# A change to a kernel

A Trainium2 kernel in Tile. Each change is traced through the code before it is run; then its result is given, and at the end why.

## The inputs

From the reference program:

~~~python
D_MODEL = 1024
BATCH = 1
SEQ = 1024
DEPTH = 1
DEC_BATCH = 8
DEC_SEQ = 4
PAST_LEN = 256
PAGE_SIZE = 128
SB_HEADS = 8
SB_HEAD_DIM = D_MODEL // 16
SB_DIM = SB_HEADS * SB_HEAD_DIM
SB_Q_BLOCK = 128
SB_BIAS_LO = -7.0
SB_BIAS_HI = -5.0
GDN_HEADS = 4
GDN_HEAD_DIM = D_MODEL // 8
GDN_DIM = GDN_HEADS * GDN_HEAD_DIM
CONV_WIDTH = 4
CONV_DIM = 3 * GDN_DIM
GDN_CHUNK = 64
D_FF = 4 * D_MODEL
NORM_EPS = 1e-6
L2_EPS = 1e-6
IN_SPLITS = (SB_DIM, SB_DIM, SB_DIM, CONV_DIM, GDN_DIM, GDN_HEADS, GDN_HEADS, D_MODEL, D_MODEL)
IN_DIM = sum(IN_SPLITS)
kernel_name = "stickbreak_gdn_parallel_hybrid_step"
F32 = jnp.float32
~~~

The reference program's inputs, by name, type and shape:

~~~text
x_prompt: float32 [1, 1024, 1024]
x_sample: float32 [8, 4, 1024]
cache_k: float32 [1, 20, 128, 8, 64]
cache_v: float32 [1, 20, 128, 8, 64]
page_table: int32 [8, 2]
state_conv: float32 [1, 8, 3, 1536]
state_ssm: float32 [1, 8, 4, 128, 128]
norm_mix_w: float32 [1, 1024]
w_in: float32 [1, 1024, 5640]
sb_bias: float32 [1, 8]
conv_w: float32 [1, 4, 1536]
a_log: float32 [1, 4]
dt_bias: float32 [1, 4]
gdn_norm_w: float32 [1, 128]
w_pa: float32 [1, 512, 1024]
w_pb: float32 [1, 512, 1024]
w_o: float32 [1, 1024, 1024]
norm_mlp_w: float32 [1, 1024]
w_up: float32 [1, 1024, 4096]
w_down: float32 [1, 4096, 1024]
norm_final_w: float32 [1024]
~~~

## The kernel

This version passes the check below. Parts that the changes do not touch are left out, as marked.

~~~python
# ... lines 1 to 4 stand in the diff
from concourse.masks import make_identity
from concourse._compat import with_exitstack
F32 = mybir.dt.float32
F32R = mybir.dt.float32r
I32 = mybir.dt.int32
I64 = mybir.dt.int64
AF = mybir.ActivationFunctionType
ALU = mybir.AluOpType
AX = mybir.AxisListType
PSUM = bass.MemoryType.PSUM
DRAM = bass.MemoryType.DRAM
P = 128
D = 1024
NP = 1024
NS = 32
T = NP + NS
# ... lines 21 to 24 left out
KT = D // P
FF = 4096
# ... lines 27 to 29 left out
NC = NP // P
EPS = 1e-6
L2_EPS = 1e-6
@with_exitstack
def hybrid_step(ctx, tc, x_prompt, x_sample, cache_k, cache_v, page_table, state_conv, state_ssm,
                norm_mix_w, w_in, sb_bias, conv_w, a_log, dt_bias, gdn_norm_w, w_pa, w_pb, w_o,
                norm_mlp_w, w_up, w_down, norm_final_w,
                y_prompt, y_sample, nk_prompt, nv_prompt, nk_sample, nv_sample,
                ncv_prompt, ncv_sample, nss_prompt, nss_sample, dbg=None):
    nc = tc.nc
    V, S_, G, PE, SY = nc.vector, nc.scalar, nc.gpsimd, nc.tensor, nc.sync
    def pool(name, bufs=1, stack=ctx, side=None, space=None):
        kw = {} if space is None else {"space": space}
        if side is not None:
            kw["side"] = side
        return stack.enter_context(tc.tile_pool(name=name, bufs=bufs, reuse_waits="tile", **kw))
# ... lines 46 to 51 stand in the diff
    psd = pool("psd", 2, space=PSUM)
    psf = pool("psf", 2, space=PSUM)
    psg = pool("psg", 2, space=PSUM)
    pst = pool("pst", 2, space=PSUM)
    def stage(wp, name):
        return wp.tile([P, 8 * P + 16], F32, tag="wst", name=name, bufs=1)[:, 0:8 * P].rearrange("p (k c) -> p k c", k=8)
    def dtile(name, f=False):
        if f:
            return psf.tile([P, 512], F32, tag="f", name=name)
        return psd.tile([P, 512], F32, tag="d", name=name)
    def gtile(name):
        return psg.tile([P, 512], F32, tag="g", name=name)
    def ttile(name):
        return pst.tile([P, 512], F32, tag="t", name=name)
    gctx = ExitStack()
    uc = pool("uc", stack=gctx, side="right")
    gw = pool("gw", stack=gctx, side="right")
    sctx = ExitStack()
    sp = pool("sp", 2, stack=sctx, side="right")
# ... lines 71 to 75 left out
    nc.scalar.dma_start(vrow[64:65, :], gdn_norm_w)
    nc.scalar.dma_start(vrow[65:73, :], norm_final_w.rearrange("(k p) -> k p", p=P))
    winv = w_in[0].rearrange("(k p) n -> p k n", p=P)
    xns, w0s = [], []
    for t in range(9):
        xn = sp.tile([P, D], F32, tag="xn", name=f"xn{t}", bufs=7)
        n = P if t < 8 else NS
        SY.dma_start(xn[:n], x_prompt[0, t * P:(t + 1) * P, :] if t < 8 else x_sample.rearrange("s t d -> (s t) d"))
        xns.append(xn)
        if t == 1:
            SY.dma_start(nmb, norm_mix_w.to_broadcast([P, D]))
        if t in (1, 3, 5):
            wp = wpool if t == 1 else gw if t == 5 else sp
            st = stage(wp, f"ws_u0{t}")
            col = {1: 2048, 3: 1536, 5: 2560}[t]
            SY.dma_start(st, winv[:, :, col:col + P])
# ... lines 92 to 97 stand in the diff
    V.memset(powc[:, 0:1], -0.5)
    V.memset(powc[:, 1:2], 0.5)
    def tr(out, in_, k=P):
        return PE.transpose(out, in_, ident[:k, :k])
    def rpow(out, in_, which, n):
        G.tensor_tensor(out, in_, powc[: out.shape[0], which:which + 1].to_broadcast([out.shape[0], n]), op=ALU.pow)
    wq = [None]
    def load_w(src, name, wp=wpool, st=None):
        nk = 8 if st is not None else src.shape[1]
        if st is None:
            st = stage(wp, f"ws_{name}")
            stv = st if nk == 8 else st.rearrange("p a b -> p (a b)").rearrange("p (k c) -> p k c", k=nk)
            wq[0] = SY.dma_start(stv, src)
        hi = wp.tile([P, 8, P], F32R, tag="wh", name=f"wh_{name}")
        lo = wp.tile([P, 8, P], F32R, tag="wl", name=f"wl_{name}")
        with tc.high_priority():
            S_.activation(hi, st, AF.Copy)
            V.tensor_tensor(lo, st, hi.bitcast(F32), op=ALU.subtract)
# ... lines 116 to 125 left out
    def spill(name):
        if dbg is not None and name in dbg:
            return dbg[name]
        return dr.tile([KT, P, T], F32, name=name)
# ... lines 130 to 161 left out
    xctx = ExitStack()
    zctx = ExitStack()
    zp = pool("zp", stack=zctx)
    xp = pool("xp", stack=xctx)
# ... lines 166 to 169 left out
    fk = pool("fk", stack=xctx)
    w0 = []
    for t in range(9):
# ... lines 173 to 176 left out
        S_.activation(junk[:n], xn[:n], AF.Square, accum_out=sst_[:n, t:t + 1])
# ... lines 178 to 182 left out
        for hf in range(2):
# ... lines 184 to 189 left out
            S_.activation(xh_, pv[:, :, :n], AF.Copy)
            V.tensor_tensor(xlc[cc][:, hf * 4:hf * 4 + 4, co:co + n], pv[:, :, :n], xh_.bitcast(F32), op=ALU.subtract)
        if t in (1, 3, 5):
            w0.append(load_w(None, f"u0{t}", gw if t == 5 else wpool, w0s[t // 2]))
# ... lines 194 to 199 left out
    sctx.close()
    def proj(jobs, f=False, wp=wpool, ws=None):
        if ws is None:
            ws = [load_w(winv[:, :, col:col + P], name, wp) for col, name, _ in jobs]
        for c, (o, n) in enumerate(CX):
# ... lines 205 to 210 left out
    def fetch_w(col):
        ahead_w[col] = stage(wpool, f"ws_c{col}")
        SY.dma_start(ahead_w[col], winv[:, :, col:col + P])
    def proj_steps(col, name, evac, done, next_col=None):
        ws = []
        def step(c, o, n):
            if not ws:
                if col not in ahead_w:
                    fetch_w(col)
                ws.append(load_w(None, name, st=ahead_w[col]))
# ... lines 221 to 229 left out
        return [lambda c=c, o=o, n=n: step(c, o, n) for c, (o, n) in enumerate(CX)]
    gk = pool("gk", stack=gctx, side="right")
# ... lines 232 to 237 left out
    G.affine_select(triu, triu, pattern=[[1, P]], compare_op=ALU.is_ge, fill=0.0, base=0, channel_multiplier=-1)
# ... lines 239 to 259 left out
        S_.activation(ax, ax, AF.Exp, scale=-1.0)
        S_.activation(ax, ax, AF.Ln, bias=1.0)
# ... lines 262 to 265 left out
    def decays():
# ... lines 267 to 273 left out
        V.tensor_tensor(wab[:, :, 32:40], wabr, wab[:, :, 0:8].bitcast(F32), op=ALU.subtract)
        for c, (o, n) in enumerate(CX):
# ... lines 276 to 304 left out
        V.tensor_tensor(egcf, eglf, cgf, op=ALU.subtract)
# ... lines 306 to 311 left out
        SY.dma_start(cg_d.rearrange("h c p -> c h p"), cgT)
    def conv_job(i, name):
        up = uc.tile([P, NP + 3], F32, tag="up", name=f"up{name}", bufs=2)
        V.memset(up[:, 0:3], 0.0)
        cv = uc.tile([P, NP + 8], F32, tag="cv", name=f"cv{name}", bufs=3)[:, 0:NP]
        def evac(c, o, n, pt):
            if c < 3:
                S_.activation(up[:, 3 + o:3 + o + n], pt[:, :n], AF.Copy)
                return
            m = NP - o
            S_.activation(up[:, 3 + o:3 + NP], pt[:, :m], AF.Copy)
            V.tensor_copy(us[:, i, :, 3:7], pt[:, m:n].rearrange("p (s t) -> p s t", s=8))
            V.tensor_scalar(cv, up[:, 0:NP], cwv(0, i), None, op0=ALU.mult)
            for j in range(1, 4):
                V.scalar_tensor_tensor(cv, up[:, j:j + NP], cwv(j, i), cv, op0=ALU.mult, op1=ALU.add)
            G.tensor_copy(cvs[:, i, 24:27], up[:, NP:NP + 3])
# ... lines 328 to 334 stand in the diff
                S_.activation(z, z, AF.Silu)
                G.tensor_copy(zs[:, h, :], z[:, NP:T])
                SY.dma_start(z_d[h], z[:, 0:NP])
        return 3072 + h * P, f"z{h}", evac
    def tr8(src, name, mk=ttile):
        ts_ = []
        for hf in range(2):
            pt = mk(f"t8_{name}_{hf}")
            for c in range(4):
                tr(pt[:, c * P:(c + 1) * P], src[:, (hf * 4 + c) * P:(hf * 4 + c + 1) * P])
            ts_.append(pt)
        return ts_
    def c8(ap):
        return ap.rearrange("p (c f) -> p c f", f=P)
    def gdn_head(h):
        (jk, kT), (jq, qT), (jv, vT) = conv_job(4 + h, f"k{h}"), conv_job(h, f"q{h}"), conv_job(8 + h, f"v{h}")
# ... lines 351 to 360 left out
        for i, (src, tag) in enumerate(((kT, "ms"), (qT, "tv"))):
            sq = gk.tile([P, NP], F32, tag=tag, name=f"sq{i}{h}")
            S_.activation(sq, src, AF.Square)
# ... lines 364 to 373 left out
        for a in range(4):
            rs = slice(32 * a, 32 * a + 32)
# ... lines 376 to 383 left out
        s1 = gk.tile([P, NC], F32, tag="s1", name=f"s1{h}", bufs=2)
        s2 = gk.tile([P, NC], F32, tag="s2", name=f"s2{h}", bufs=2)
        s3 = gk.tile([P, NC], F32, tag="s3", name=f"s3{h}", bufs=2)
        V.tensor_tensor(s1, rk, beta[:, :, h], op=ALU.mult)
# ... lines 388 to 393 left out
        for c in range(NC):
            sl = slice(c * P, (c + 1) * P)
            S_.activation(E1[:, sl], E1[:, sl], AF.Abs, bias=ncg[:, c, h:h + 1])
        S_.activation(E1, E1, AF.Exp, scale=-1.0)
        G.affine_select(c8(E2), c8(E1), pattern=[[0, NC], [1, P]], compare_op=ALU.is_ge, fill=0.0, base=0,
                        channel_multiplier=-1)
        G.affine_select(c8(E1), c8(E1), pattern=[[0, NC], [-1, P]], compare_op=ALU.is_gt, fill=0.0, base=0,
                        channel_multiplier=1)
        for c0 in range(0, NC, 2):
            pt = ttile(f"kk{h}_{c0}")
            for c in (c0, c0 + 1):
                sl = slice(c * P, (c + 1) * P)
# ... lines 406 to 408 left out
            for c in (c0, c0 + 1):
                sl = slice(c * P, (c + 1) * P)
# ... lines 411 to 414 left out
        for hf, pt in enumerate(tr8(kT, f"k{h}")):
            S_.activation(kn[:, hf * 512:(hf + 1) * 512], pt, AF.Copy)
# ... lines 417 to 423 left out
        G.memset(tv, 0.0)
        G.affine_select(tv, tv, pattern=[[1, 32], [-1, 32]], compare_op=ALU.not_equal, fill=1.0, base=0,
                        channel_multiplier=0)
        for k in range(31):
# ... lines 428 to 432 left out
            V.tensor_tensor(tv[:, k + 1:32, 0:k + 1], tv[:, k + 1:32, 0:k + 1], o3, op=ALU.subtract)
        SY.dma_start(tv_d[h].rearrange("b c i j -> (b c) (i j)"), tv.rearrange("s i j -> s (i j)"))
        t32 = gk.tile([P, NP], F32, tag="t32", name=f"t32{h}")
        G.memset(t32, 0.0)
# ... lines 437 to 440 left out
        for hf, pt in enumerate(tr8(vT, f"v{h}")):
            V.tensor_tensor(c8(vb[:, hf * 512:(hf + 1) * 512]), c8(pt),
                            s1[:, hf * 4:hf * 4 + 4].unsqueeze(2).to_broadcast([P, 4, P]), op=ALU.mult)
# ... lines 444 to 446 left out
        V.tensor_tensor(qe, qT, qe, op=ALU.mult)
# ... lines 448 to 450 left out
        cs_ = [slice(c * P, (c + 1) * P) for c in range(NC)]
        xf = gk.tile([P, NC, 32], F32, tag="tv", name=f"xf{h}")
        p1, p2 = gtile(f"l1{h}").rearrange("p (c f) -> p c f", f=64), gtile(f"l2{h}").rearrange("p (c f) -> p c f", f=64)
        halves = [(slice(64 * a, 64 * a + 32), slice(64 * a + 32, 64 * a + 64)) for a in range(2)]
# ... lines 455 to 457 left out
        for ra, rb in halves:
            S_.activation(xf[ra], p1[ra, :, 0:32], AF.Copy)
# ... lines 460 to 477 left out
        for r in range(2):
            S_.activation(every(x2, r), both(p3, r), AF.Copy)
# ... lines 480 to 483 left out
        for hf in range(2):
            hs = slice(hf * 512, (hf + 1) * 512)
            p5 = gtile(f"wt{h}_{hf}")
            for i in range(4):
                c = hf * 4 + i
                kb = gk.tile([P, P], F32, tag="kb", name=f"kb{h}_{c}", bufs=2)
                V.tensor_scalar(kb, kn[:, cs_[c]], s3[:, c:c + 1], None, op0=ALU.mult)
                PE.matmul(p5[:, i * P:(i + 1) * P], lhsT=kb, rhs=U[:, cs_[c]], start=True, stop=True)
            S_.activation(nw[:, hs], p5, AF.Copy, scale=-1.0)
# ... lines 493 to 495 left out
        for c in range(NC):
            sl = slice(c * P, (c + 1) * P)
# ... lines 498 to 504 left out
            S_.activation(yv, p6[:, 0:P], AF.Copy)
# ... lines 506 to 516 left out
            S_.activation(on[:, sl], p7[:, 0:P], AF.Copy)
            S_.activation(jk_, p7[:, 0:P], AF.Square, accum_out=f_[:, c:c + 1])
# ... lines 519 to 522 left out
        V.tensor_tensor(f_, f_, rq2, op=ALU.mult)
        V.tensor_scalar(f_, f_, 1.0 / P, EPS, op0=ALU.mult, op1=ALU.add)
        V.reciprocal(f_, f_)
        V.tensor_tensor(f_, f_, rq2, op=ALU.mult)
        rpow(f_, f_, 1, NC)
        for c in range(NC):
            sl = slice(c * P, (c + 1) * P)
            V.tensor_scalar(on[:, sl], on[:, sl], f_[:, c:c + 1], None, op0=ALU.mult)
        for hf, pt in enumerate(tr8(on, f"o{h}", gtile)):
            sl = slice(hf * 512, hf * 512 + 512)
# ... lines 533 to 536 left out
    gctx.close()
    bctx = ExitStack()
    bk = pool("bk", stack=bctx, side="right")
# ... lines 540 to 542 left out
    G.iota(rowi, pattern=[[0, 16]], base=0, channel_multiplier=1)
    V.tensor_scalar(idx, idx, P, None, op0=ALU.mult)
    V.tensor_tensor(idx, idx, rowi, op=ALU.add)
# ... lines 546 to 548 left out
    def keys(s):
        kg = bk.tile([P, 2, 512], F32, tag="kg", name=f"kg{s}", bufs=2)
        for pg in range(2):
            G.indirect_dma_start(kg[:, pg, :], None, ckf, bass.IndirectOffsetOnAxis(ap=idx[:, 2 * s + pg:2 * s + pg + 1], axis=0))
        kt = bk.tile([P, 4, 260], F32, tag="kts", name=f"kts{s}", bufs=4)
        for p2 in range(2):
# ... lines 555 to 558 left out
            S_.activation(kt[:, 2 * p2:2 * p2 + 2, 0:256], pt.rearrange("p (a f) -> p a f", a=2), AF.Copy)
        kts_[s] = kt
    def values(s):
        vgs[s] = bk.tile([P, 2, 512], F32, tag="vg", name=f"vg{s}", bufs=4)
        for pg in range(2):
            G.indirect_dma_start(vgs[s][:, pg, :], None, cvf, bass.IndirectOffsetOnAxis(ap=idxv[:, 2 * s + pg:2 * s + pg + 1], axis=0))
# ... lines 565 to 567 left out
    def values_at(mark, ss):
        with tc.issue_after(mark.ins):
# ... lines 570 to 572 left out
    dctx = ExitStack()
    dk = pool("dk", stack=dctx, side="right")
    blkf = blk.rearrange("p b t -> p (b t)")
    V.memset(blk, 1.0)
    G.affine_select(blk, blk, pattern=[[-4, 32], [0, 4]], compare_op=ALU.is_ge, fill=0.0, base=0, channel_multiplier=1)
    G.affine_select(blk, blk, pattern=[[4, 32], [0, 4]], compare_op=ALU.is_ge, fill=0.0, base=3, channel_multiplier=-1)
    G.affine_select(ublk, blkf, pattern=[[1, P]], compare_op=ALU.is_ge, fill=0.0, base=0, channel_multiplier=-1)
    G.affine_select(lblk, blkf, pattern=[[-1, P]], compare_op=ALU.is_gt, fill=0.0, base=0, channel_multiplier=1)
# ... lines 581 to 583 left out
    G.affine_select(ms8, ms8, pattern=[[1, NSEQ], [-1, NSEQ], [0, 4]], compare_op=ALU.not_equal, fill=1.0, base=0,
# ... lines 585 to 598 left out
    G.tensor_copy(cvs[:, :, 0:24].rearrange("p i (s j) -> p i s j", s=8), us[:, :, :, 4:7])
    for b in range(3):
# ... lines 601 to 604 left out
        S_.activation(cvo, pt[0:27, :], AF.Copy)
        bs = slice(b * 512, (b + 1) * 512)
# ... lines 607 to 612 left out
    for i, src in enumerate((qd, kd, vd)):
        tr(ptn[:, i * P:(i + 1) * P], src)
    qkv = dk.tile([P, 3 * P], F32, name="dqkv")
    S_.activation(qkv, ptn[:, 0:3 * P], AF.Copy)
# ... lines 617 to 620 left out
    V.tensor_reduce(dss, sq2, axis=AX.X, op=ALU.add)
    V.tensor_scalar(dss, dss, L2_EPS, None, op0=ALU.add)
# ... lines 623 to 635 left out
    V.tensor_scalar(gb, ones, dg_, None, op0=ALU.mult)
# ... lines 637 to 646 left out
    V.tensor_scalar(dE, pcd[:, 0:P], dcg[:, 0:1], None, op0=ALU.subtract)
    S_.activation(dE, dE, AF.Abs)
    S_.activation(dE, dE, AF.Exp, scale=-1.0)
    dE1 = dk.tile([P, P], F32, name="dE1")
    V.tensor_tensor(dE1, dE, lblk, op=ALU.mult)
    V.tensor_tensor(dE, dE, ublk, op=ALU.mult)
# ... lines 653 to 655 left out
    V.tensor_tensor(degc, dcg[:, 1:2], dcg[:, 0:1], op=ALU.subtract)
# ... lines 657 to 660 left out
    V.tensor_tensor(ds1, drk, db_, op=ALU.mult)
    V.tensor_tensor(ds2, drk2, db_, op=ALU.mult)
# ... lines 663 to 675 left out
    for i, i0 in enumerate((4, 0)):
# ... lines 677 to 689 left out
    for it in range(3):
        py = gtile(f"dy{it}")
        PE.matmul(py[:, 0:P], lhsT=dMT, rhs=dy, start=True, stop=True)
        dy = dk.tile([P, P], F32, tag="dyt", name=f"dyt{it}", bufs=2)
        mark = V.tensor_tensor(dy, dr_, py[:, 0:P], op=ALU.subtract)
# ... lines 695 to 702 left out
    S_.activation(dj, don, AF.Square, accum_out=df)
    V.tensor_tensor(df, df, drq2, op=ALU.mult)
    V.tensor_scalar(df, df, 1.0 / P, EPS, op0=ALU.mult, op1=ALU.add)
    V.reciprocal(df, df)
    V.tensor_tensor(df, df, drq2, op=ALU.mult)
    rpow(df, df, 1, 1)
    V.tensor_scalar(don, don, df, None, op0=ALU.mult)
# ... lines 710 to 714 left out
    SY.dma_start(o_d[4:8, :, NP:T].rearrange("h p c -> p h c"), dot)
    dkp = dk.tile([P, P], F32, name="dkp")
    V.tensor_scalar(dkp, knd, degc, None, op0=ALU.mult)
# ... lines 718 to 723 left out
    for hf in range(2):
        pts = [(gtile if h % 2 == 0 else ttile)(f"dst{h}{hf}") for h in range(GH)]
        for h in range(GH):
            hs = slice(32 * h, 32 * h + 32)
            PE.matmul(pts[h], lhsT=dkp[hs, :], rhs=vexp[hs, 4 * hf:4 * hf + 4, :].rearrange("p s v -> p (s v)"),
# ... lines 729 to 733 left out
    dctx.close()
# ... lines 735 to 737 left out
    for p in range(4):
        for nm, col, keep_s in (("q", 0, qsT), ("k", 512, ksT), ("v", 1024, vsT)):
            hi = lo = f = None
            if nm != "q":
                f = fk.tile([P, T], F32, tag="ft", name=f"{nm}f{p}", bufs=NFT)
# ... lines 743 to 746 left out
            def ev(c, o, n, pt, f=f, hi=hi, lo=lo, keep_s=keep_s[:, p, :]):
                m = min(n, NP - o)
                with tc.high_priority():
                    if hi is not None:
                        S_.activation(hi[:, o:o + m], pt[:, :m], AF.Copy)
                    if lo is not None:
                        V.tensor_tensor(lo[:, o:o + m], pt[:, :m], hi[:, o:o + m].bitcast(F32), op=ALU.subtract)
                    if f is not None:
                        S_.activation(f[:, o:o + m], pt[:, :m], AF.Copy)
# ... lines 756 to 758 left out
            if nm != "q":
                nt = fk.tile([P, NP], F32, tag="ft", name=f"nt{nm}{p}", bufs=NFT)
                for hf, pt in enumerate(tr8(f, f"n{nm}{p}", lambda n_: dtile(n_, True))):
                    S_.activation(nt[:, hf * 512:(hf + 1) * 512], pt, AF.Copy)
# ... lines 763 to 766 left out
            if nm == "k":
                lo = f[:, 0:NP]
                V.tensor_tensor(lo, lo, hi.bitcast(F32), op=ALU.subtract)
            if nm != "v":
                for dst, src in zip(q_d if nm == "q" else k_d, (hi.bitcast(F32), lo)):
                    SY.dma_start(dst[p], src)
    brow = bk.tile([P, 1], F32, name="brow")
    t48 = bk.tile([P, 8], F32, name="t48")
    V.tensor_tensor(t48, sbb, m84, op=ALU.mult)
    V.tensor_reduce(brow, t48, axis=AX.X, op=ALU.add)
# ... lines 777 to 785 left out
    V.tensor_tensor(sel, sgrp.unsqueeze(2).to_broadcast([P, 4, 4]), m4.unsqueeze(1).to_broadcast([P, 4, 4]), op=ALU.mult)
    pns = [ttile("pks_n"), ttile("pvs_n")]
    nats = []
    for nm, srcT, pt, dst in (("k", ksT, pns[0], nk_sample), ("v", vsT, pns[1], nv_sample)):
# ... lines 790 to 792 left out
        S_.activation(t_, pt[0:NS, :], AF.Copy)
        SY.dma_start(dst[0].rearrange("s t h d -> (s t) (h d)"), t_)
        nats.append(t_)
# ... lines 796 to 803 left out
    def fetch_head(p, rs, tiles):
        for r in range(2):
            for tl, src in zip(tiles, (q_d[r], k_d[0], k_d[1])):
                SY.dma_start(tl[64 * r:64 * r + 64].bitcast(F32), src[p, rs])
        return tiles
    head0 = fetch_head(0, slice(0, 64), [zp.tile([P, NP], F32R, tag="zz", name="qs0")]
                       + [fk.tile([P, NP], F32R, tag="ft", name=f"{nm}0", bufs=NFT) for nm in ("kh", "kl")])
    for g in range(2):
# ... lines 812 to 834 left out
        V.tensor_tensor(ds_, ds_, dp, op=ALU.mult)
# ... lines 836 to 844 left out
        S_.activation(dw.rearrange("p a b -> p (a b)"), pw[:, 0:2 * P], AF.Copy)
        dwn = bk.tile([32, P], F32, tag="dwn", name=f"dwn{g}")
        S_.activation(dwn, pw[0:32, 2 * P:3 * P], AF.Copy)
        pav = ttile(f"dav{g}")
        for pg in range(3):
            for s4 in range(4):
                rs = slice(32 * s4, 32 * s4 + 32)
# ... lines 852 to 862 left out
    SY.dma_start(o_d[0:4, :, NP:T].rearrange("h p c -> p h c"), osT)
    bctx.close()
    actx = ExitStack()
    ak = pool("ak", 2, stack=actx, side="right")
    LAG = 4
    def attn_load(hh):
        p, a = hh // 2, hh % 2
        rs = slice(64 * a, 64 * a + 64)
        return fetch_head(p, rs, [ak.tile([P, NP], F32R, tag=nm, name=f"{nm}{hh}") for nm in ("qs", "kh", "kl")])
    def scores(blk):
# ... lines 873 to 875 left out
        qsl = slice(i * P, n)
# ... lines 877 to 883 left out
        G.affine_select(s[:, qsl], s[:, qsl], pattern=[[-1, P]], compare_op=ALU.is_gt, fill=0.0, base=0,
                        channel_multiplier=1)
        am = ak.tile([P, NP], F32, tag="am", name=f"am{hh}_{i}", bufs=2)
        G.tensor_scalar(am[:, :n], s[:, :n], -1.0, 1.0, op0=ALU.mult, op1=ALU.add)
# ... lines 888 to 892 left out
    def transposed(blk, s):
        hh, i = blk
        wt = ak.tile([P, NP], F32, tag="wt", name=f"wt{hh}_{i}", bufs=3)
        for b0 in range(0, i + 1, 4):
# ... lines 897 to 900 left out
            S_.activation(wt[:, b0 * P:(b0 + bn) * P], pt[:, :bn * P], AF.Copy)
# ... lines 902 to 907 left out
    def values_of(blk):
# ... lines 909 to 911 left out
        if hh < 6:
# ... lines 913 to 917 left out
            rs = slice(64 * a, 64 * a + 64)
# ... lines 919 to 925 left out
            S_.activation(oTs[hh][:, m, :], po[:, 0:P], AF.Copy)
# ... lines 927 to 934 left out
        for b in range(i + 1):
            for x in range(2):
                rs = slice(64 * x, 64 * x + 64)
                PE.matmul(po[rs, 0:P], lhsT=vn[:, b, rs], rhs=wts[6 + x, i][:, b * P:(b + 1) * P], start=(b == 0), stop=(b == i))
        cs_ = slice(i * P, (i + 1) * P)
        S_.activation(oah3[:, cs_], po[:, 0:P], AF.Copy)
        V.tensor_tensor(oal3[:, cs_], po[:, 0:P], oah3[:, cs_].bitcast(F32), op=ALU.subtract)
# ... lines 942 to 948 left out
        hh, _ = blks[x]
# ... lines 950 to 954 left out
    def stage_b(x, fill):
        ahead = state[min(x + LAG, NB - 1)][1]
        with tc.issue_after(ahead.ins):
            wts[blks[x]], last = transposed(blks[x], state[x][0])
        if x:
            with tc.issue_after(last.ins):
# ... lines 961 to 972 left out
    def gate_steps(j, b):
        gt = fk.tile([P, T], F32, tag="ft", name=f"gt{b}_{j}", bufs=NFT)
# ... lines 975 to 1003 left out
    for x, (j, b) in enumerate(gjobs[11:]):
        for c in range(len(CX)):
            fills.append(lambda j=j, b=b, c=c: gate_step(j, b, c))
            t = 4 * x + c
            if t % 2 == 1 and t >= 3:
                fills.append(lambda t=(t - 3) // 2: residual_step(t))
    pipeline(0, SPLIT, fills)
    ofb0 = zp.tile([P, 4, 256], F32, tag="zz", name="ofb0")
    SY.dma_start(ofb0, o_d[4:8, :, 0:256].rearrange("k p c -> p k c"))
    xctx.close()
    tbctx = ExitStack()
    oa3 = pool("oa3", stack=tbctx)
    oah3 = oa3.tile([P, T], F32R, name="oah3")
    oal3 = oa3.tile([P, T], F32R, name="oal3")
    tbp = pool("tbp", stack=tbctx)
    z2p = pool("z2p", stack=tbctx)
    ofs = oa3.tile([P, NS], F32, name="ofs")
    SY.dma_start(ofs, o_d[3, :, NP:T])
    S_.activation(oah3[:, NP:T], ofs, AF.Copy)
    V.tensor_tensor(oal3[:, NP:T], ofs, oah3[:, NP:T].bitcast(F32), op=ALU.subtract)
    wpav = w_pa[0].rearrange("(k p) n -> p k n", p=P)
    wpbv = w_pb[0].rearrange("(k p) n -> p k n", p=P)
    def dense4(pt, w_, jj, xh_, xl_, n):
        cs_ = slice(jj * P, (jj + 1) * P)
        dense(pt, [w_[0][:, k, cs_] for k in range(4)], [w_[1][:, k, cs_] for k in range(4)], xh_, xl_, n)
# ... lines 1029 to 1034 stand in the diff
        obl[c] = obp.tile([P, 4, CX[c][1]], F32R, name=f"obl{c}")
    for c in range(len(CX)):
        ob_tiles(c)
    for c, (o, n) in enumerate(CX):
        if c == 0:
            st = ofb0
        else:
            if c == 1:
                st = z2p.tile([P, 4, 288], F32, tag="zz", name="ofb1")[:, :, 0:256]
            elif c == 2:
                st = obp.tile([P, 4, 256], F32, name="ofb2")
            else:
                st = z2p.tile([P, 4, 288], F32, tag="zz", name="ofb3")
            mark = SY.dma_start(st, o_d[4:8, :, o:o + n].rearrange("k p c -> p k c"))
        with tc.high_priority():
            S_.activation(obh[c], st, AF.Copy)
            V.tensor_tensor(obl[c], st, obh[c].bitcast(F32), op=ALU.subtract)
# ... lines 1052 to 1055 left out
    def pb_step(j, c, first):
# ... lines 1057 to 1060 left out
        if jp and first:
            with tc.issue_after(mark.ins), tc.issue_after(wq[0].ins):
# ... lines 1063 to 1068 left out
    steps = [lambda j=j, c=c, f=(x == 0): pb_step(j, c, f) for j in range(KT) for x, c in enumerate(range(4))]
# ... lines 1070 to 1072 left out
    for k in range(2):
        st = zp.tile([P, T], F32, tag="zz", name="ofa0") if k == 0 else z2p.tile([P, 4 * 288], F32, tag="zz", name="ofa1")[:, 0:T]
        SY.dma_start(st, o_d[k])
        ofa.append(st)
    obctx.close()
    actx.close()
    oactx = ExitStack()
    oap = pool("oap", stack=oactx)
    woctx = ExitStack()
    wop = pool("wop", 2, stack=woctx, side="right")
    def pad(tp_, words, name):
        G.memset(tp_.tile([P, words], F32, name=name, bufs=1), 0.0)
    pad(wop, 16, "wgap")
    mctx = ExitStack()
    mp = pool("mp", stack=mctx, side="right")
    gaps = ExitStack()
    gap = pool("gap", 2, stack=gaps, side="right")
    oA = [None] * 3 + [(oah3, oal3)]
    for k in range(3):
        oh = oap.tile([P, T], F32R, name=f"oah{k}")
        ol = oap.tile([P, T], F32R, name=f"oal{k}")
        if k == 2:
            st = oap.tile([P, T], F32, name="ofa2")
# ... lines 1096 to 1098 left out
        S_.activation(oh, st, AF.Copy)
        V.tensor_tensor(ol, st, oh.bitcast(F32), op=ALU.subtract)
        oA[k] = (oh, ol)
    HN = T // 2
    QG, GO, HP, MP = (256, 272), (0, 256), 576, 544
    CQ = [(h, g, h * HN + GO[g], QG[g]) for h in range(2) for g in range(2)]
    ks = (3, 0, 1, 2)
    ms_ = []
    for jp in range(4):
        wa = load_w(wpav[:, :, jp * 256:(jp + 1) * 256], f"pa{jp}")
        for jj in range(2):
# ... lines 1110 to 1112 left out
            ga = gap.tile([P, T], F32, tag="ga", name=f"ga{j}")
            SY.dma_start(ga, gA_d[j])
            for c, (h, g, o, n) in reversed(list(enumerate(CQ))):
                pt = dtile(f"pa{j}_{c}", f=(c % 2 == 1))
                cs_ = slice(jj * P, (jj + 1) * P)
                dense(pt, [wa[0][:, k, cs_] for k in ks], [wa[1][:, k, cs_] for k in ks],
                      [oA[k][0][:, o:o + n] for k in ks], [oA[k][1][:, o:o + n] for k in ks], n)
                g_ = ga[:, o:o + n]
                V.tensor_tensor(g_, pt[:, :n], g_, op=ALU.mult)
                V.tensor_tensor(g_, g_, tbs[j][:, o:o + n], op=ALU.add)
                mo = mh[:, h, GO[g]:GO[g] + n]
                S_.activation(mo, g_, AF.Copy)
                V.tensor_tensor(ml_[:, h, GO[g]:GO[g] + n], g_, mo.bitcast(F32), op=ALU.subtract)
            ms_.append((mh, ml_))
    gaps.close()
    oactx.close()
    tbctx.close()
# ... lines 1130 to 1135 stand in the diff
    xg = [None, None]
    xg[0] = pool("xg0", stack=xg_ctx[0])
    kxctx = ExitStack()
    xkp = pool("xkp", 3, stack=kxctx)
    tctx = ExitStack()
    tp = pool("tp", 2, stack=tctx, side="right")
    wov = w_o[0].rearrange("(k p) n -> p k n", p=P)
    wuv = w_up[0].rearrange("(k p) n -> p k n", p=P)
    wdv = w_down[0].rearrange("(k p) n -> p k n", p=P)
    h_d = dr.tile([FF // P, P, T], F32, name="h_d")
    NPU, NPL = 3, 2
    hc_d = dr.tile([FF // P // 2 - NPL, 7, P, HN], F32, name="hc_d")
    def by_group(ap, g):
        return ap.rearrange("p (h n) -> p h n", h=2)[:, :, GO[g]:GO[g] + QG[g]]
    def split(src, hi, lo):
        S_.activation(hi, src, AF.Copy)
        V.tensor_tensor(lo, src, hi.bitcast(F32), op=ALU.subtract)
    def load_8(src, name):
        wh = wop.tile([P, 8, P], F32R, tag="wh", name=f"wh_{name}")
        wl = wop.tile([P, 8, P], F32R, tag="wl", name=f"wl_{name}")
        for q in range(2):
            qs_ = slice(4 * q, 4 * q + 4)
            st = wop.tile([P, 4, P], F32, tag="wst", name=f"ws_{name}{q}")
            SY.dma_start(st, src[:, qs_, :])
# ... lines 1160 to 1164 left out
    def out_proj(g):
        n = QG[g]
        gs = slice(GO[g], GO[g] + n)
        sqa[g] = nrm.tile([P, 2, n], F32, tag="sqa", name=f"sqa{g}")
        for j in range(KT):
            wh, wl = load_8(wov[:, :, j * P:(j + 1) * P], f"wo{g}{j}")
            xr = tp.tile([P, 2, n], F32, tag="xr", name=f"xr{g}{j}", bufs=3)
            SY.dma_start(xr, by_group(xT_d[j], g))
# ... lines 1173 to 1177 left out
            SY.dma_start(by_group(x1_d[j], g), xr)
# ... lines 1179 to 1181 left out
            S_.activation(xks[g, kk][:, q, r], xr, AF.Copy, scale=mlw[:, j:j + 1])
            if j == 0:
                S_.activation(sqa[g], xr, AF.Square)
            else:
                sq = tp.tile([P, 2, n], F32, tag="sq", name=f"sq{g}{j}")
                S_.activation(sq, xr, AF.Square)
                V.tensor_tensor(sqa[g], sqa[g], sq, op=ALU.add)
    Xh, Xl = [[None] * 8, [None] * 8], [[None] * 8, [None] * 8]
    def blocks(g):
        for i in range(8 - g):
            Xh[g][i] = xg[g].tile([P, 4, (256, 288)[g]], F32R, name=f"Xh{g}{i}")[:, :, 0:QG[g]]
            Xl[g][i] = xg[g].tile([P, 4, (256, 288)[g]], F32R, name=f"Xl{g}{i}")[:, :, 0:QG[g]]
    def norm(g):
        n = QG[g]
# ... lines 1196 to 1202 left out
        with tc.high_priority():
            V.tensor_scalar(rs2[:TN], pss[:TN, 0:8], 1.0 / D, EPS, op0=ALU.mult, op1=ALU.add)
            rpow(rs2[:TN], rs2[:TN], 0, 8)
            for h in range(2):
# ... lines 1207 to 1211 left out
                S_.activation(R2[:, h], prb[:, :n], AF.Copy)
        for kk in range(2):
# ... lines 1214 to 1219 left out
            def put(i, src):
                ks_ = slice(2 * kk, 2 * kk + 2)
                split(src, Xh[g][i][:, ks_], Xl[g][i][:, ks_])
# ... lines 1223 to 1227 left out
            V.tensor_tensor(x11, x12, x11, op=ALU.subtract)
            V.tensor_tensor(x12, x22, x12, op=ALU.subtract)
            V.tensor_tensor(x22, x22, x11, op=ALU.subtract)
            V.tensor_tensor(x21, x22, x21, op=ALU.subtract)
            put(2, x22)
            put(3, x12)
            put(4, x11)
            put(5, x21)
    NF = FF // P // 2
    mk4 = [lambda n_: dtile(n_), lambda n_: dtile(n_, True), gtile, ttile]
    bank = [0]
    def next_bank(name):
        bank[0] += 1
        return mk4[bank[0] % 4](name)
    def combos(f, g, t):
        V.tensor_tensor(t[:, 4], t[:, 3], t[:, 0], op=ALU.subtract)
        V.tensor_tensor(t[:, 3], t[:, 6], t[:, 3], op=ALU.subtract)
# ... lines 1245 to 1252 stand in the diff
        rows = (t[:, 0:4:3], t[:, 1:7:5])
        for r in range(2):
            wh, wl = load_8(wuv[:, :, (f + NF * r) * P:(f + NF * r + 1) * P], f"up{f}{r}")
            for h, (i, ii) in enumerate(((0, 1), (7, 6))):
                pt = next_bank(f"pu{f}{g}{r}_{h}")
                dense(pt, wh, wl, [Xh[g][i][:, k] for k in range(4)] + [Xh[g][ii][:, k] for k in range(4)],
                      [Xl[g][i][:, k] for k in range(4)] + [Xl[g][ii][:, k] for k in range(4)], n)
                S_.activation(rows[r][:, h], pt[:, :n], AF.Relu)
            S_.activation(rows[r], rows[r], AF.Square)
            if f < NPL:
                SY.dma_start(by_group(h_d[f + NF * r], g), rows[r])
        if f >= NPL:
            combos(f, g, t)
    def up_weights(f):
        a = wop.tile([P, 8, P], F32, tag="wh", name=f"ua{f}")
        b = wop.tile([P, 8, P], F32, tag="wl", name=f"ub{f}")
        SY.dma_start(a, wuv[:, :, f * P:(f + 1) * P])
        SY.dma_start(b, wuv[:, :, (f + NF) * P:(f + NF + 1) * P])
        s1 = u7b.tile([P, 4, P], F32, tag="us1", name=f"us1{f}")
        out = []
        def put(src):
# ... lines 1274 to 1277 left out
            split(src, hi, lo)
            out.append(([hi[:, k] for k in range(4)], [lo[:, k] for k in range(4)]))
        a11, a12, a21, a22 = a[:, 0:4], a[:, 4:8], b[:, 0:4], b[:, 4:8]
        put(a11)
        put(a12)
        V.tensor_tensor(s1, a21, a22, op=ALU.add)
        V.tensor_tensor(a21, a11, a21, op=ALU.subtract)
        V.tensor_tensor(a11, s1, a11, op=ALU.subtract)
        put(a11)
        put(a21)
        put(s1)
        put(a22)
        V.tensor_tensor(a12, a12, a11, op=ALU.subtract)
        put(a12)
        return out
    def up_products(w7, f, g):
        pts = []
        n = QG[g]
        for i in range(7):
            pt = next_bank(f"pu{f}{g}_{i}")
            dense(pt, w7[i][0], w7[i][1], [Xh[g][i][:, k] for k in range(4)], [Xl[g][i][:, k] for k in range(4)], n)
            pts.append(pt[:, :n])
        p1, p2, p6, p7, p5, p4, p3 = pts
        t = seven(f"t{f}{g}", g)
        u1, u2 = t[:, 2], t[:, 5]
        S_.activation(u1, p1, AF.Copy)
        with tc.high_priority():
            V.tensor_tensor(t[:, 0], p2, u1, op=ALU.add)
            V.tensor_tensor(u1, p6, u1, op=ALU.add)
            V.tensor_tensor(u2, p7, u1, op=ALU.add)
            V.tensor_tensor(u1, p5, u1, op=ALU.add)
# ... lines 1309 to 1322 stand in the diff
    norm(0)
    out_proj(1)
    tctx.close()
    mctx.close()
# ... lines 1327 to 1333 stand in the diff
    for f in range(NPU):
        up_plain(f, 0)
    kxctx.close()
    u7a = pool("u7a", stack=uctx)
    pad(u7a, 16, "agap")
# ... lines 1339 to 1345 stand in the diff
    xg_ctx[1].close()
    woctx.close()
    xg_ctx[0].close()
    nctx.close()
    fctx, mxctx, rwctx = ExitStack(), ExitStack(), ExitStack()
    h2 = pool("h2", 12, stack=fctx)
    w2 = pool("w2", 8, stack=fctx)
    pad(w2, 16, "w2gap")
    fp = pool("fp", stack=fctx)
    acp = pool("acp", stack=mxctx)
    rw = pool("rw", 5, stack=rwctx, side="right")
    wdf = w_down[0].rearrange("(f p) n -> f p n", p=P)
    HJ = KT // 2
    HD2 = D // 2
    hq = [None]
    def split2(tl):
        S_.activation(tl[:, 0], tl[:, 1].bitcast(F32), AF.Copy)
        V.tensor_tensor(tl[:, 1], tl[:, 1].bitcast(F32), tl[:, 0].bitcast(F32), op=ALU.subtract)
    def load_h(src, name, eng=SY):
        tl = h2.tile([P, 2, HP], F32R, tag="h", name=name)[:, :, 0:HN]
        hq[0] = eng.dma_start(tl[:, 1].bitcast(F32), src)
        split2(tl)
        return tl
    PARTS = {"a11": (0, 0), "a12": (1, 0), "a21": (0, 1), "a22": (1, 1)}
    def load_part(q, f, nm, eng=SY):
        r, c = PARTS[nm]
        return eng.dma_start(q[nm], wdf[f + NF * r, :, c * HD2:(c + 1) * HD2])
    def quarters(f):
# ... lines 1374 to 1389 stand in the diff
        return ap[:, h * HN:(h + 1) * HN]
    def targets(i, j):
        if i == 1:
            return half(ys[j], 0)
        if i == 6:
            return half(ys[j], 1)
        if i == 5:
            return half(ys[j + HJ], 0)
        return acc[i, j]
    def combine(i, j):
        def add(out, x):
            V.tensor_tensor(out, out, x, op=ALU.add)
        if i == 1:
            add(half(ys[j], 0), acc[0, j])
        elif i == 2:
            add(acc[2, j], acc[0, j])
        elif i == 3:
            add(acc[3, j], acc[2, j])
            add(half(ys[j + HJ], 0), acc[3, j])
            add(half(ys[j + HJ], 1), acc[3, j])
        elif i == 4:
            add(half(ys[j + HJ], 1), acc[4, j])
            add(acc[2, j], acc[4, j])
            add(half(ys[j], 1), acc[2, j])
    YLOAD = {1: (0, 0), 3: (HJ, 0), 4: (0, 1), 6: (HJ, 1)}
    last_q = [None]
    def queued(load, keep_=True):
        with ExitStack() as st:
            if last_q[0] is not None:
                st.enter_context(tc.issue_after(last_q[0].ins))
            r = load()
        if keep_:
            last_q[0] = r if hasattr(r, "ins") else hq[0]
        return r
    groups = [list(range(2, 6)), list(range(6, 11)), list(range(11, 16))]
    for gi, fs in enumerate(groups):
        qs2 = [quarters(f) for f in fs]
        if gi:
            for q, f in zip(qs2, fs):
                for nm in PARTS:
                    queued(lambda: load_part(q, f, nm), False)
        for i in range(7):
            hs, ws = [None] * len(fs), [None] * len(fs)
            for n, (q, f) in enumerate(zip(qs2, fs)):
                if gi == 0 and i < 3:
                    for nm in (("a11",), ("a12",), ("a21", "a22"))[i]:
                        if i == 0:
                            load_part(q, f, nm, G)
                        else:
# ... lines 1439 to 1459 stand in the diff
                    dst = targets(i, j)[:, ns_]
                    with tc.high_priority():
                        if gi == 0 and i in (0, 2, 3, 4):
                            S_.activation(dst, pt[:, :n], AF.Copy)
                        elif i == 5:
# ... lines 1465 to 1472 stand in the diff
    lp = pool("lp", 3, stack=fctx)
    fl = list(range(NPL)) + list(range(NF, NF + NPL))
    wd = [wlp.tile([P, 2, D], F32R, name=f"wd{f}") for f in fl]
    hid = [[], []]
    for c in range(2):
        for i, f in enumerate(fl):
            cs_ = slice(c * HD2, (c + 1) * HD2)
            st = wlp.tile([P, HD2], F32, tag="wst", name=f"wds{f}_{c}", bufs=3)
            SY.dma_start(st, wdf[f, :, cs_])
            S_.activation(wd[i][:, 0, cs_], st, AF.Copy)
            V.tensor_tensor(wd[i][:, 1, cs_], st, wd[i][:, 0, cs_].bitcast(F32), op=ALU.subtract)
            if c == 0:
                hid[0].append(load_h(half(h_d[f], 0), f"hp{f}_0"))
    pad(wlp, 8, "wlgap")
    hid[1] = [load_h(half(h_d[f], 1), f"hp{f}_1") for f in fl]
    sa = lp.tile([P, T], F32, name="sa", bufs=1)
    sl = lp.tile([P, T], F32, name="sl", bufs=1)
    stages = [[0, 1], [2, 3], [4, 5], [6, 7, 8]]
    bk2 = [lambda n_: dtile(n_), lambda n_: dtile(n_, True)]
    for c, tiles in enumerate(stages):
        _, g, o, q = CQ[c]
        o2 = GO[g]
        for j in range(KT):
            cs_ = slice(j * P, (j + 1) * P)
            pt = bk2[j % 2](f"pv{c}_{j}")
            hs = hid[c // 2]
            dense(pt, [w[:, 0, cs_] for w in wd], [w[:, 1, cs_] for w in wd], [h[:, 0, o2:o2 + q] for h in hs],
                  [h[:, 1, o2:o2 + q] for h in hs], q)
# ... lines 1501 to 1503 left out
            if j == 0:
                S_.activation(sa[:, o:o + q], yv_, AF.Square)
            else:
                sb_ = lp.tile([P, q], F32, tag="sb", name=f"sb{c}_{j}") if j < KT - 1 else sl[:, o:o + q]
                S_.activation(sb_, yv_, AF.Square)
                if j < KT - 1:
                    V.tensor_tensor(sa[:, o:o + q], sa[:, o:o + q], sb_, op=ALU.add)
            S_.activation(yv_, yv_, AF.Copy, scale=vec[:, 65 + j:66 + j])
        with tc.high_priority():
# ... lines 1513 to 1516 left out
            for i, t in enumerate(tiles):
                n = P if t < 8 else NS
                PE.matmul(pf[:n, i:i + 1], lhsT=sa[:, t * P:t * P + n], rhs=ones[:, 0:1], start=True, stop=False)
                PE.matmul(pf[:n, i:i + 1], lhsT=sl[:, t * P:t * P + n], rhs=ones[:, 0:1], start=False, stop=True)
            V.tensor_scalar(fr[:, 0:2], pf[:, 0:2], 1.0 / D, EPS, op0=ALU.mult, op1=ALU.add)
            if m == 3:
                V.tensor_scalar(fr[:NS, 2:3], pf[:NS, 2:3], 1.0 / D, EPS, op0=ALU.mult, op1=ALU.add)
            rpow(fr, fr, 0, 3)
        for i, t in enumerate(tiles):
            n = P if t < 8 else NS
            fo = lp.tile([P, D], F32, tag="fo", name=f"fo{t}")
            for hf in range(2):
                pt = (gtile, ttile)[hf](f"fin{t}_{hf}") if i < 2 else dtile(f"fin{t}_{hf}", hf == 1)
                for j in range(4):
                    tr(pt[:n, j * P:(j + 1) * P], ys[4 * hf + j][:, t * P:t * P + n])
                if hf == 0:
                    S_.activation(fo[:n, 0:512], pt[:n], AF.Copy, scale=fr[:n, i:i + 1])
                else:
# ... lines 1535 to 1540 stand in the diff
_OUTS = [(1, 1024, 1024), (8, 4, 1024), (1, 1, 8, 128, 8, 64), (1, 1, 8, 128, 8, 64), (1, 8, 4, 8, 64), (1, 8, 4, 8, 64),
         (1, 1, 3, 1536), (1, 8, 3, 1536), (1, 1, 4, 128, 128), (1, 8, 4, 128, 128)]
def kernel(**inputs):
    import numpy as _np
    import concourse.bacc as _bacc
    from concourse.bass_utils import run_bass_kernel_spmd as _run
    nc = _bacc.Bacc("TRN2", target_bir_lowering=False, num_devices=1)
    arrays, args = {}, []
    for name in _INS:
        a = _np.ascontiguousarray(inputs[name])
        arrays[f"in_{name}_dram"] = a
        args.append(nc.dram_tensor(f"in_{name}_dram", a.shape, mybir.dt.from_np(a.dtype), kind="ExternalInput").ap())
    for i, shape in enumerate(_OUTS):
        args.append(nc.dram_tensor(f"out_{i}_dram", shape, F32, kind="ExternalOutput").ap())
    with tile.TileContext(nc, schedule_with_timeline_sim=True) as tc:
        hybrid_step(tc, *args)
    r = _run(nc, [arrays], core_ids=[0])
    return tuple(r.results[0][f"out_{i}_dram"] for i in range(len(_OUTS)))
~~~

## The check

Each version is built for the chip and then run in the instruction-level simulator with its race detector on. The run must end, and the outputs must be finite and agree with the reference within bounds. A version can fail by a data race, a semaphore race, a deadlock, NaN or inf, wrong values, a read of memory that it has not written, or a refusal by the build. The simulator fills memory that was never written with NaN and refuses most reads of bytes that still belong to an earlier tile. Tile gives a tile its slot at its first write; tiles of one tag take their slots in the order in which the code first writes them, while other ready work may be reordered; a deadlock over slots is found when the kernel is built.

## Change 1, to the kernel above

~~~diff
--- before.py
+++ after.py
@@ -1,4 +1,4 @@
-from contextlib import ExitStack
+from contextlib import ExitStack, contextmanager, nullcontext
 import concourse.bass as bass
 import concourse.tile as tile
 from concourse import mybir
@@ -46,6 +46,7 @@
     cst = pool("cst")
     wctx = ExitStack()
     wpool = pool("wpool", 2, stack=wctx)
+    wpad = wpool.tile([P, 32], F32, name="wpad", bufs=1)
     kctx = ExitStack()
     keep = pool("keep", stack=kctx)
     dr = ctx.enter_context(tc.tile_pool(name="dr", bufs=1, space=DRAM))
@@ -92,6 +93,7 @@
             w0s.append(st)
     ident = cst.tile([P, P], F32, name="ident")
     make_identity(nc, ident)
+    V.memset(wpad, 0.0)
     ones = cst.tile([P, P], F32, name="ones")
     V.memset(ones, 1.0)
     powc = cst.tile([P, 2], F32, name="powc")
@@ -328,7 +330,7 @@
             S_.activation(cv, cv, AF.Silu)
         return (1536 + i * P, f"u{name}", evac), cv
     def z_job(h):
-        z = zp.tile([P, T + 48], F32, tag="zz", name=f"z{h}")[:, 0:T]
+        z = zp.tile([P, T + 16], F32, tag="zz", name=f"z{h}")[:, 0:T]
         def evac(c, o, n, pt):
             S_.activation(z[:, o:o + n], pt[:, :n], AF.Copy)
             if c == 3:
@@ -1029,6 +1031,7 @@
     tbs = [tbp.tile([P, T], F32, name=f"tb{j}") for j in range(KT)]
     obctx = ExitStack()
     obp = pool("obp", stack=obctx)
+    V.memset(obp.tile([P, 32], F32, name="obpad"), 0.0)
     obh, obl = [None] * 4, [None] * 4
     def ob_tiles(c):
         obh[c] = obp.tile([P, 4, CX[c][1]], F32R, name=f"obh{c}")
@@ -1130,6 +1133,8 @@
     zctx.close()
     kctx.close()
     wctx.close()
+    tlctx = ExitStack()
+    tlp = pool("tlp", stack=tlctx)
     nctx = ExitStack()
     nrm = pool("nrm", stack=nctx)
     xg_ctx = [ExitStack(), ExitStack()]
@@ -1245,8 +1250,11 @@
         V.tensor_tensor(t[:, 2], t[:, 6], t[:, 4], op=ALU.subtract)
         V.tensor_tensor(t[:, 5], t[:, 2], t[:, 1], op=ALU.subtract)
         SY.dma_start(hc_d[f - NPL, :, :, GO[g]:GO[g] + QG[g]].rearrange("i p n -> p i n"), t)
+    sevens = [0]
     def seven(name, g):
-        return up_.tile([P, 7, QG[g]], F32, tag="t", name=name)
+        sevens[0] += 1
+        return (up_, tlp)[sevens[0] % 2 == 0].tile([P, 7 * QG[1] + 8], F32, tag="t", name=name)[:, 0:7 * QG[g]].rearrange(
+            "p (i n) -> p i n", i=7)
     def up_plain(f, g):
         t = seven(f"tp{f}{g}", g)
         n = QG[g]
@@ -1309,14 +1317,18 @@
             V.tensor_tensor(t[:, 6], p5, u2, op=ALU.add)
             V.tensor_tensor(t[:, 1], u2, p4, op=ALU.subtract)
             V.tensor_tensor(t[:, 3], p3, u1, op=ALU.add)
-        rows = (t[:, 0:4:3], t[:, 1:7:5])
-        for r in range(2):
-            S_.activation(rows[r], rows[r], AF.Relu)
-            S_.activation(rows[r], rows[r], AF.Square)
-            if f < NPL:
-                SY.dma_start(by_group(h_d[f + NF * r], g), rows[r])
-        if f >= NPL:
-            combos(f, g, t)
+        def tail():
+            rows = (t[:, 0:4:3], t[:, 1:7:5])
+            for r in range(2):
+                S_.activation(rows[r], rows[r], AF.Relu)
+                S_.activation(rows[r], rows[r], AF.Square)
+                if f < NPL:
+                    SY.dma_start(by_group(h_d[f + NF * r], g), rows[r])
+            if f >= NPL:
+                combos(f, g, t)
+        if (f, g) == (NF - 1, 1):
+            return tail
+        tail()
     out_proj(0)
     pad(wop, 40, "wtop")
     blocks(0)
@@ -1327,7 +1339,7 @@
     uctx = ExitStack()
     xg[1] = pool("xg1", stack=xg_ctx[1], side="right")
     blocks(1)
-    up_ = pool("up_", 2, stack=uctx, side="right")
+    up_ = pool("up_", stack=uctx, side="right")
     pad(up_, 16, "ugap")
     u7b = pool("u7b", stack=uctx, side="right")
     norm(1)
@@ -1339,7 +1351,7 @@
     for f in range(NPU, NF):
         w7 = up_weights(f)
         for g in range(2):
-            up_products(w7, f, g)
+            last_rows = up_products(w7, f, g)
         if f < 2 * NPU:
             up_products(up_weights(f - NPU), f - NPU, 1)
     uctx.close()
@@ -1374,16 +1386,21 @@
         return {nm: rw.tile([P, HD2], F32, tag=nm, name=f"{nm}_{f}") for nm in ("a21", "s1", "a22", "a12", "a11")}
     def weight_part(q, f, i):
         if i == 2:
-            V.tensor_tensor(q["s1"], q["a21"], q["a22"], op=ALU.add)
-            V.tensor_tensor(q["a21"], q["a11"], q["a21"], op=ALU.subtract)
-            V.tensor_tensor(q["a11"], q["s1"], q["a11"], op=ALU.subtract)
+            G.tensor_tensor(q["s1"], q["a21"], q["a22"], op=ALU.add)
+            G.tensor_tensor(q["a21"], q["a11"], q["a21"], op=ALU.subtract)
+            G.tensor_tensor(q["a11"], q["s1"], q["a11"], op=ALU.subtract)
         elif i == 3:
-            V.tensor_tensor(q["a12"], q["a12"], q["a11"], op=ALU.subtract)
+            G.tensor_tensor(q["a12"], q["a12"], q["a11"], op=ALU.subtract)
         src = q[("a11", "a12", "a11", "a21", "s1", "a22", "a12")[i]]
         tl = w2.tile([P, 2, HD2], F32R, tag="w", name=f"w{f}_{i}")
-        S_.activation(tl[:, 0], src, AF.Copy)
-        V.tensor_tensor(tl[:, 1], src, tl[:, 0].bitcast(F32), op=ALU.subtract)
+        first_w.append((S_.activation(tl[:, 0], src, AF.Copy),
+                        V.tensor_tensor(tl[:, 1], src, tl[:, 0].bitcast(F32), op=ALU.subtract)))
         return tl
+    first_w = []
+    @contextmanager
+    def after_first():
+        with tc.issue_after(first_w[3][0].ins), tc.issue_after(first_w[3][1].ins):
+            yield
     ys = [None] * KT
     acc = {}
     def half(ap, h):
@@ -1439,21 +1456,29 @@
                             queued(lambda: load_part(q, f, nm))
             for n, f in enumerate(fs):
                 ld = lambda: load_h(hc_d[f - NPL, i], f"hc{f}_{i}", G if gi == 0 and i == 0 else SY)
-                hs[n] = queued(ld) if gi == 0 and i else ld()
+                with after_first() if (gi, i) == (0, 1) else nullcontext():
+                    hs[n] = queued(ld) if gi == 0 and i else ld()
             with tc.high_priority() if gi == i == 0 else ExitStack():
                 ws = [weight_part(q, f, i) for q, f in zip(qs2, fs)]
+            if gi == i == 0:
+                with after_first():
+                    last_rows()
             if gi == 0 and i == 0:
                 ys[:] = [fp.tile([P, T], F32, name=f"y{j}") for j in range(KT)]
             if gi == 0 and i in YLOAD:
                 j0, h = YLOAD[i]
                 for j in range(j0, j0 + HJ):
                     queued(lambda: SY.dma_start(half(ys[j], h), half(x1_d[j], h)))
-            for j in range(HJ):
-                if gi == 0 and i in (0, 2, 3, 4):
-                    acc[i, j] = acp.tile([P, HN], F32, name=f"acc{i}_{j}")
-                cs_ = slice(j * P, (j + 1) * P)
-                for g, n in enumerate(QG):
-                    ns_ = slice(GO[g], GO[g] + n)
+            if gi == 0 and i in (0, 2, 3, 4):
+                if i == 4:
+                    in_t = tlp.tile([P, 7 * QG[1] + 8], F32, tag="t", name="acc4")
+                for j in range(HJ):
+                    acc[i, j] = (in_t[:, j * HN:(j + 1) * HN] if i == 4 and j < 3
+                                 else acp.tile([P, HN], F32, name=f"acc{i}_{j}"))
+            for g, n in enumerate(QG):
+                ns_ = slice(GO[g], GO[g] + n)
+                for j in range(HJ):
+                    cs_ = slice(j * P, (j + 1) * P)
                     pt = next_bank(f"pw{gi}{i}_{j}{g}")
                     dense(pt, [w[:, 0, cs_] for w in ws], [w[:, 1, cs_] for w in ws], [h[:, 0, ns_] for h in hs],
                           [h[:, 1, ns_] for h in hs], n)
@@ -1465,8 +1490,8 @@
                             V.tensor_tensor(dst, dst, pt[:, :n], op=ALU.subtract)
                         else:
                             V.tensor_tensor(dst, pt[:, :n], dst, op=ALU.add)
-                if gi == len(groups) - 1:
-                    combine(i, j)
+                    if g and gi == len(groups) - 1:
+                        combine(i, j)
     mxctx.close()
     rwctx.close()
     wlp = pool("wlp", stack=fctx, side="right")
@@ -1535,6 +1560,7 @@
                     V.tensor_scalar(fo[:n, 512:1024], pt[:n], fr[:n, i:i + 1], None, op0=ALU.mult)
             SY.dma_start(y_prompt[0, t * P:t * P + P, :] if t < 8 else y_sample.rearrange("s t d -> (s t) d"), fo[:n])
     fctx.close()
+    tlctx.close()
 _INS = ['x_prompt', 'x_sample', 'cache_k', 'cache_v', 'page_table', 'state_conv', 'state_ssm', 'norm_mix_w', 'w_in',
         'sb_bias', 'conv_w', 'a_log', 'dt_bias', 'gdn_norm_w', 'w_pa', 'w_pb', 'w_o', 'norm_mlp_w', 'w_up', 'w_down',
         'norm_final_w']
~~~

### Trace

1. Hunks in order.
   - Imports: `contextmanager`, `nullcontext`.
   - `wpad`: 32 words in `wpool`, later `V.memset(wpad, 0.0)`.
   - `z_job`: tag `zz` request goes from T+48 to T+16 words.
   - `obpad`: 32 words in `obp`, memset.
   - `tlp`: new one-slot pool opened after `wctx.close()`, closed after `fctx.close()`.
   - `seven`: alternates `up_` and `tlp`, tag `t`, 1912 words; `up_` drops from 2 slots to 1.
   - `up_products`: the relu, square and `combos` part becomes `tail`, returned for (15, 1) and called inside the down loop.
   - `weight_part`: four ops move from V to G; `first_w` and `after_first` are added.
   - `acc` is allocated before the loop, with `acc[4, 0..2]` inside a `tlp` tile; the g loop goes outside j; `combine` runs at g = 1.

2. Pads. `wpad` and `obpad` are only written, never read, by fp32 SBUF memsets. Each costs 128 bytes. The `zz` tile drops from 4416 to 4288 bytes. Other visible `zp` users of the tag need at most T = 1056 words, which is below 1072; `z` is sliced to T. Each still fits.

3. Does `z` alias or overrun after shrinking? The evac writes `z[:, o:o + n]` up to T = 1056, inside 1072. It closes on that bound.

4. Which pool holds the deferred tile? `sevens[0] % 2 == 0` selects `tlp`. `up_plain(f, 0)` for f = 0, 1, 2 gives calls 1, 2, 3. The loop f = 3..15 makes 13 × 2 = 26 calls, plus one extra for f = 3, 4, 5, in all 29. First trip: f=3 makes calls 4, 5, 6. Middle: f=6 makes calls 13 and 14. Last: f=15 makes 31 (g=0) and 32 (g=1). Call 32 is even, so its tile is in `tlp`. `uctx.close()` therefore releases nothing that `tail` touches.

5. Is `last_rows` a function when called? The last assignment is for f = 15, g = 1, where `(f, g) == (NF - 1, 1)` holds with NF = 16. The extra call under `if f < 2 * NPU` does not assign it. The closure binds that call's own `t`, f and g. Earlier calls run `tail()` immediately and return None, which is overwritten.

6. Contents for the tail. Before returning, `up_products` writes t[0], t[1], t[3] and t[6]. `rows` are indices 0, 3 and 1, 6. `combos` writes t[4] first, rewrites t[3], then t[2] and t[5]; lines between belong to the unchanged function. Every PSUM product is consumed before the return, so the delay holds no bank. The slice `[:, 0:7 * QG[g]]` is 1792 or 1904 words of 1912, divisible by 7.

7. DRAM order. The delayed tail writes `hc_d[13]`, columns 256:528. Group 0 reads `hc_d[f - NPL, i]` for f = 2..5, hence rows 0..3. Row 13 is read only in group 2, traced after the tail, and Tile tracks that write before the read. The first dimension of `hc_d` is 14, so 13 is in range.

8. Can `after_first` index too early or form a cycle? Group 0 has four f, so after `ws` at i = 0 `first_w` has indices 0..3. Both users, `last_rows()` and the loads at (0, 1), come later. The edges go from the fourth weight's ACT and V instructions to later ACT and V work. Those weights need `a11` loads from G and four of eight `w2` slots; they need nothing from the tail. The released `xg`, `wop` and `up_` tiles have readers in products, none in the tail. No cycle appears.

9. `acc4` in `tlp`. `in_t` is first written at gi = 0, i = 4, after the tile of call 32 in tag order. That tile is released by the tail's `SY.dma_start` to `hc_d`, whose inputs depend on call 32's products, the tail's own ops and step 8's edges. `in_t[:, j * HN:(j + 1) * HN]` for j = 2 ends at 1584, under 1912. `acc[4, 3]` is its own tile. Is anything read before writing? At gi = 0, i = 4 the branch `S_.activation(dst, pt[:, :n], AF.Copy)` fills both column ranges, 0:256 and 256:528, of every j before group 1 adds.

10. Loop swap. For each i, all j at g = 0 run, then all j at g = 1. `combine(i, j)` in group 2 fires at g = 1, when both column ranges of target j are updated. Its operands carry the same j or j + HJ and come from earlier i: `combine(4, j)` uses `acc[4, j]`, `acc[2, j]` and ys halves. No other j reads these, so the arithmetic order per element stays. Each trip takes one of eight PSUM tiles from four pools of two, and it is drained before reuse.

11. GpSimd ops. The `q` tiles are fp32 SBUF, [128, 512]; no PSUM operand is involved. The Trainium skill's GPSIMD reference says consecutive Pool instructions do not synchronise cores; here every operand starts at partition 0, so each core reads its own partitions, and Tile places waits between these ops as well. The in-place `a11`: `a21` is computed from the old `a11` first, and the i = 0 weight read `a11` earlier; the first write-after-read is on GpSimd itself, the second is across engines, and Tile orders both. `s1` is written at i = 2 and read at i = 4. Values are unchanged.

12. Pool nesting. Left side: `tlp`, `nrm`, `xg0`, `xkp`, later `u7a`. All above `tlp` close before `fctx` opens, `fctx` closes before `tlctx`, and the right side never holds `tlp`. The order is last in, first out.

13. Space in the down phase, in bytes: h2 12×4608 = 55296; w2 32768 plus 64 for its pad; fp 33792; acp 13×2112 = 27456; rw 25×2048 = 51200; tlp 7648. The sum is 208224, with `cst` on top. The Trainium skill's SBUF page gives about 208 KiB usable, so `cst` has about 4600. Before, the same sum was 206912. `cst` visibly holds ident and ones (512 each) and powc; its other tiles are left out, as are some tiles of the `out_proj` phase, which gains 7648 bytes. No overflow can be shown.

14. Weighing. Nothing printed leads to a race, a cycle or an unwritten read. The riskiest access is the tail on `t` after `uctx.close()`, closed by call number 32 choosing `tlp`. The residual doubt is space in left-out allocations. The forecast is that the version passes.

Verdict before the run: it passes the check (chance of passing: 80 in 100).

### Result

The version passed the check.

## Why change 1 passed

A near version was refused by the build:

~~~text
ValueError: Not enough space for pool "rw" with 50 kb per partition, max_allocated=0 in MemoryType.SB. There was 46.5625 kb per partition left
  Pool allocated at kernel.py:45
  line 1579, in kernel: hybrid_step(tc, *args)
~~~

From that version to this one:

~~~diff
--- before.py
+++ after.py
@@ -1471,6 +1471,9 @@
                     queued(lambda: SY.dma_start(half(ys[j], h), half(x1_d[j], h)))
             if gi == 0 and i in (0, 2, 3, 4):
+                if i == 4:
+                    in_t = tlp.tile([P, 7 * QG[1] + 8], F32, tag="t", name="acc4")
                 for j in range(HJ):
-                    acc[i, j] = acp.tile([P, HN], F32, name=f"acc{i}_{j}")
+                    acc[i, j] = (in_t[:, j * HN:(j + 1) * HN] if i == 4 and j < 3
+                                 else acp.tile([P, HN], F32, name=f"acc{i}_{j}"))
             for g, n in enumerate(QG):
                 ns_ = slice(GO[g], GO[g] + n)
~~~

The place where the near version broke is SBUF space in the down phase. `tlp` stays open there with one slot of 1912 words, 7648 bytes, while `acp`, `fp`, `h2`, `w2` and `rw` are also allocated.

What keeps it inside is `in_t[:, j * HN:(j + 1) * HN] if i == 4 and j < 3`. Three accumulators of 2112 bytes move into the `tlp` slot, so `acp` holds 13 tiles instead of 16 and shrinks by 6336 bytes.

The near version lacks that line, and its message gives 50 kb needed for `rw` and 46.5625 kb left. Adding 6.1875 KiB gives 52.75 KiB, so `rw` fits with 2.75 KiB over. The rule, from the message, is that a pool must fit whole in what is left.

The borrowed slot is sound. Of 32 `seven` calls the last, even, is the deferred (15, 1) tile in `tlp`. `in_t` asks for the same tag and is first written at group 0, i = 4, after `last_rows()` is traced at i = 0. Its three slices end at word 1584 of 1912. Copies fill columns 0:256 and 256:528 of each before a later group adds.

On a chip. No chip run of this version is shown, and a pass in the simulator leaves that open.

The trace in hindsight. The forecast was right. Steps 4, 9 and 13 decided it: the deferred tile is in `tlp`, `acc4` follows it there, and the pools sum to 208224 bytes. Step 13 gave the earlier sum as 206912 but did not say that keeping 16 `acp` tiles beside `tlp` would make 214560, above its limit of about 208 KiB.

Step 6, "lines between belong to the unchanged function": no line stands between; t[2] and t[5] follow t[3] directly. Step 10, "come from earlier i": `acc[4, j]` is the target of i = 4 itself, complete at g = 1.

Step 13 rested on left-out `cst` and `out_proj` allocations; the passing build settles both. The near message implies 2816 bytes spare after `rw`.

To carry over. When a change keeps a pool open into a later phase, add up every pool of that phase in bytes, and check whether tiles moved into the kept slot pay for it. Then check the slot's previous tile is finished first and the slices fit.
